# A change to a kernel

A Trainium2 kernel in raw Bass. Each change is traced through the code before it is run; then its result is given, and at the end why.

## The inputs

From the reference program:

~~~python
D_MODEL = 1024
BATCH = 1
SEQ = 256
DEPTH = 2
MIX_WIDTH = D_MODEL
SSD_HEADS = 8
SSD_HEAD_DIM = 64
SSD_INNER = SSD_HEADS * SSD_HEAD_DIM
SSD_GROUPS = 2
SSD_STATE = 128
SSD_CONV = 4
SSD_CHUNK = 256
SSD_XBC = SSD_INNER + 2 * SSD_GROUPS * SSD_STATE
SC_HEADS = 4
SC_HEAD_DIM = 64
SC_WIDTH = SC_HEADS * SC_HEAD_DIM
SC_CONV = 3
NSA_HEADS = 4
NSA_HEAD_DIM = 64
NSA_WIDTH = NSA_HEADS * NSA_HEAD_DIM
NSA_KV = NSA_HEAD_DIM
CMP_BLOCK = 32
CMP_STRIDE = 16
CMP_HIDDEN = 128
SEL_BLOCK = 64
SEL_TOPK = 16
SEL_LOCAL = 2
WINDOW = 512
Q_BLOCK = 128
ROPE_THETA = 10000.0
D_FF = 2752
FFN_CONV = 3
EPS = 1e-6
NEG = -1e30
FORCE = 1e9
IN_SIZES = (SSD_INNER, SSD_XBC, SSD_HEADS, SC_WIDTH, SC_WIDTH, SC_WIDTH, NSA_WIDTH,
            NSA_KV, NSA_KV, NSA_KV, NSA_KV, NSA_KV, NSA_KV, 3 * NSA_HEADS)
N_IN = sum(IN_SIZES)
GRID_W = 64
CTX_LEN = 256
N_MIXERS = 4
N_MOD = 9
D_FF_2 = 2816
ROPE_BASE = 10000.0
ROPE_DIM = 64
NEG_INF = -1e30
MLA_HEADS = 8
MLA_Q_RANK = 512
MLA_NOPE = 128
def setup_inputs(seed=0):
    out = dict(first_inputs(seed))
    for name, value in second_inputs(seed + 1).items():
        if name != "x":
            out[name + "_2"] = value
    return out
def setup_inputs(seed=0):
    import zlib
    import numpy as np
    out = dict(_drawn_inputs(seed))
    spreads = {}
    factors = {'ssd_d': 5.875,
     'ssd_norm_w': 3.509,
     'cmp_k_pos': 8.0,
     'cmp_v_pos': 8.0,
     'ffn_norm_w': 3.17,
     'ffn_conv_b': 3.16,
     'final_norm_w': 2.776,
     'mod_b_2': 2.872,
     'norm_g_2': 8.0,
     'final_norm_g_2': 2.802,
     'mla_q_norm_2': 8.0,
     'mla_kv_norm_2': 8.0,
     'swa_sink_2': 8.0}
    for name, (base, spread) in spreads.items():
        noise = np.random.default_rng([zlib.crc32(name.encode()), seed]).standard_normal(out[name].shape)
        drawn = base * np.exp(spread * noise) if base else spread * noise
        out[name] = jnp.asarray(drawn.astype(out[name].dtype))
    for name, factor in factors.items():
        out[name] = (out[name] * factor).astype(out[name].dtype)
    return out
~~~

## The kernel

This version passes the check below. Parts that the changes do not touch are left out, as marked.

~~~python
from contextlib import ExitStack
import concourse.bass as bass
import numpy as np
from concourse import mybir
F32 = mybir.dt.float32
F32R = mybir.dt.float32r
ALU = mybir.AluOpType
ACT = mybir.ActivationFunctionType
AXX = mybir.AxisListType.X
P = 128
DM = 1024
KD = DM // P
T = 256
# ... lines 14 to 22 left out
CMP_BLOCK, CMP_STRIDE, N_CMP = 32, 16, 15
# ... lines 24 to 30 left out
RAW = 4
HALVES = 2
PANEL = 2048
# ... lines 34 to 37 left out
MOD_PANELS = LAYERS * N_MOD * DM // MODW
# ... lines 39 to 41 left out
for _l in range(LAYERS):
    STAGES += [(f"l{_l}_in", 13, PANEL), (f"l{_l}_out", 4, PANEL), (f"l{_l}_up", FF1_TILES, PANEL),
# ... lines 44 to 50 left out
IN_ORDER = (0, 1, 3, 7, 8, 9, 10, 11, 12, 5, 6, 4)
IN_PANELS = len(IN_ORDER)
MIXED = (6, 4, 5, 0, 1, 2, 3, 7)
# ... lines 54 to 58 left out
SPLIT_AT = {}
for _name, _count, _ in STAGES:
    _order = IN_ORDER if _name.endswith("_in") else DOWN_ORDER if _name == "mla_down" else range(_count)
# ... lines 62 to 64 left out
    for _at in _split:
        SPLIT_AT[_at] = len(SPLIT_AT)
# ... lines 67 to 69 left out
for _name, _steps in ([("l0_down", [*range(0, 14, 2), 13, 15]), ("l1_in", IN_ORDER[5:8:2]), ("l1_out", range(1, 2)),
# ... lines 71 to 79 left out
IN_TWO_GOES = {("l1_in", IN_ORDER[7]), ("l1_out", 1)}
assert all(len(MOD_STEPS[at]) == 1 for at in IN_TWO_GOES)
WHOLE_AFTER = {}
for _l in range(LAYERS):
    WHOLE_AFTER[f"l{_l}_in", IN_ORDER[6]] = [(f"l{_l}_cmp", n) for n in range(2)]
STREAM = ([(name, count, width, True) for name, count, width in STAGES] + [("mod", MOD_PANELS, KD * MODW, False)]
          + [(f"l{l}_cmp", 2, PANEL, False) for l in range(LAYERS)] + [(f"mla_pair{p}", 2, PAIR_W, False) for p in range(4)])
def raws_of(name, n):
    return [(name, 1), (name, 2)] if name.endswith("_in") and n == 1 else [(name, n)]
_mods = {SPLIT_AT[at] + 2: chunks for at, chunks in MOD_STEPS.items()}
ORDER, RAW_AT = [], {}
for (_name, _n), _k in SPLIT_AT.items():
    ORDER += [(n, j, KD * P if n.endswith("_in") and j == 1 else WIDTH[n]) for n, j in raws_of(_name, _n)]
    ORDER += [(n, j, PANEL) for n, j in WHOLE_AFTER.get((_name, _n), ())]
    ORDER += [("mod", g, DM) for g in _mods.get(_k, ())]
# ... lines 95 to 102 left out
    out, at = {}, 0
# ... lines 104 to 107 left out
PARAMS, PARAM_W = table(
# ... lines 109 to 112 left out
    + [("final1", KD), ("cond", KD * 2), ("mod_norm", LAYERS * 3 * KD), ("mod_b", LAYERS * N_MOD * KD),
# ... lines 114 to 119 left out
        self.at = {}
    def take(self, name, n):
        base = self.at.get(name, 0)
        self.at[name] = base + n
# ... lines 124 to 131 left out
def raw_slot(name, n):
    return RAW_AT[name, n] % RAW
def landed_value(name, n):
    return RAW_AT[name, n] // RAW * 16 + 16
def half_used(name, n):
    blocks = (name.endswith("_in") and n == 2) or (name == "swa_qkv" and n in (4, 5)) or ff1_pair(name, n)
    return name.endswith("_in") and n == 1, blocks
def ff1_pair(name, n):
    return name in FF1_UP and n == FF1_TILES - 1
def landed_part(name, n, x):
    first, blocks = half_used(name, n)
    if blocks:
        return x[:, 0:PANEL].rearrange("p (t k c) -> p t k c", t=2, k=KD)[:, :, :, 0:64]
    return x[:, 0:KD * P if first else WIDTH[name]]
def split_part(name, n, x):
    first, blocks = half_used(name, n)
    at = KD * P if (name, n) == raws_of(name, 1)[-1] and name.endswith("_in") else 0
    if blocks:
        return x[:, at:at + KD * P].rearrange("p (k t c) -> p t k c", k=KD, t=2)
    return x[:, 0:KD * P if first else WIDTH[name]]
# ... lines 152 to 158 left out
def half_slot(name, n):
    return SPLIT_AT[name, n] % HALVES
def two_blocks(nc, xT, ctxT, params_d, consts_d, weights, out_d):
    ctx = ExitStack()
    with ctx:
        bytes_at = [nc.sbuf_base + 31 & ~31]
        def sb(name, shape, dt=F32, at=None):
            off = bytes_at[0] if at is None else at
            size = 4 * int(np.prod(shape[1:])) + 31 & ~31
            if at is None:
                bytes_at[0] += size
            assert off + size <= nc.sbuf_usable_end, name
            return nc.alloc_sbuf_tensor_at("sb_" + name, shape, dt, offset=off)
        sems = {}
        def S(name):
            if name not in sems:
                sems[name] = ctx.enter_context(nc.semaphore(name))
            return sems[name]
        raw = [sb(f"raw{s}", [P, PANEL]) for s in range(RAW)]
        w_hi = [sb(f"w_hi{s}", [P, PANEL], F32R) for s in range(HALVES)]
        w_lo = [sb(f"w_lo{s}", [P, PANEL], F32R) for s in range(HALVES)]
        res = sb("res", [P, KD, 2 * T])
        H = bytes_at[0]
        bytes_at[0] += 32768
        h_wide = [sb(f"h_{n}", [P, KD, 2 * T], F32R, at=H + 16384 * i) for i, n in enumerate(("hi", "lo"))]
        h_thin = [sb(f"hx_{n}", [P, KD, T], F32R, at=H + 8192 * i) for i, n in enumerate(("hi", "lo"))]
        raw_in = [sb(f"raw_{n}", [P, KD - 1, RAW_W], F32R, at=H + 16384 + 7232 * i) for i, n in enumerate(("hi", "lo"))]
        ropet = sb("ropet", [P, 2, 2 * T], at=H + 16384)
        cbT = sb("cbT", [P, GROUPS, 384], at=H + 20480)
        tpos = sb("tpos", [P, CMP_BLOCK * N_CMP + 20], at=H + 23552)
        tpos_of = tpos[:, 0:CMP_BLOCK * N_CMP].rearrange("p (c i n) -> p c i n", c=2, i=CMP_BLOCK // 2)
        kvr = sb("kvr", [P, T], at=H + 25600)
        kvv = sb("kvv", [P, T], at=H + 28672)
        sct = sb("sct", [P, 2, T], at=H + 26624)
# ... lines 193 to 202 left out
        cond = sb("cond", [P, 2, DM])
# ... lines 204 to 212 left out
        A = bytes_at[0]
        bytes_at[0] += 12288
        sbS = sb("sbS", [P, 2, 512], at=A)
        sbP = sb("sbP", [P, 2, 512], at=A + 4096)
        sbPT = sb("sbPT", [P, 2, 512], at=A + 8192)
        nP = sb("nP", [P, 2, 2, 512], at=A)
        nPT = sb("nPT", [P, 2, 512], at=A + 8192)
        decays = [sb(f"decays{i}", [P, 2, 384], at=H + at) for i, at in enumerate((16384, 29696))]
        latP = sb("latP", [P, 2, 2, 512], at=A)
        latPT = sb("latPT", [P, 2, 512], at=A + 8192)
        q_scale = sb("q_scale", [P, 3, 4])
        sil = sb("sil", [P, 2, 2 * T], at=A)
        prod = sb("prod", [P, 2 * T], at=A + 4096)
# ... lines 226 to 232 stand in the diff
        swr = sb("swr", [P, 2, 2 * T], at=A)
        nPC = sb("nPC", [P, 2, 2, 16])
        hid_parts = sb("hid_parts", [P, P])
        pick = sb("pick", [P, 2, N_CMP])
# ... lines 237 to 241 left out
        hid = sb("hid", [P, 2, N_CMP])
        kc = sb("kc", [P, 2, N_CMP])
        vc = sb("vc", [N_CMP, 64])
        bank = [ctx.enter_context(nc.psum_tensor(f"bank{b}", [P, 512], F32)) for b in range(8)]
# ... lines 246 to 256 left out
        U, at = region(0, U_TILES, UW)
        xc, at = region(at, 8, T)
        xdt, at = region(at, 2, INNER)
        yss = U[:, 0:4, PAD:UW]
        nsa_y = U[:, 4:6, PAD:UW]
        krq, at = region(at, 4, T)
        tm, at = region(at, 2, TM)
        acsT, at = region(at, T)
        nPCT, at = region(at, 2, P)
        lat_hi = sb("lat_hi", [P, 6, 512], F32R, at=M)
        lat_lo = [sb(f"lat_lo{i}", [P, 3, 512], F32R, at=H + 16384 * i + 10240) for i in range(2)]
        key_rope, at = region(6 * 512, 512)
# ... lines 269 to 279 left out
        sq_q, at = region(KD * 2 * T, 8, T)
        sq_qrot, at = region(at, 8, T)
        sq_k, at = region(at, SWA_KV, 512)
        sq_v, at = region(at, 4, T)
# ... lines 284 to 308 left out
        swa_out_bank = bank[0][:, 0:T]
        def out_bank(m):
            return bank[(0, 2, 3, 4, 5, 6, 0, 2)[m]]
        def in_bank(j):
# ... lines 313 to 319 stand in the diff
        def swa_unit(u):
            return u // 2, u % 2, slice(u % 2 * P, (u % 2 + 1) * P), halves
        def streams(n):
            return [(s, s * T) for s in range(n // T)]
        block = ctx.enter_context(nc.Block())
        @block.sync
        def _(sp):
# ... lines 327 to 329 left out
            for k, (name, n, width) in enumerate(ORDER):
                if (name, n) == ("l0_in", 1):
                    sp.dma_start(params[:, :], params_d).then_inc(S("params_in"), 16)
                if (name, n) == ("l0_in", 2):
# ... lines 334 to 337 left out
                slot = raw_slot(name, n)
# ... lines 339 to 341 left out
                sp.dma_start(raw[slot][:, 0:width], src[:, 0:width]).then_inc(S(f"landed{slot}"), 16)
# ... lines 343 to 363 left out
        def _(pe):
# ... lines 365 to 377 left out
            def panel(name, n):
                pe.wait_ge(S("raw_free"), RAW_AT[raws_of(name, n)[-1]] + 1 + RAW)
                slot = half_slot(name, n)
                return w_hi[slot], w_lo[slot]
            def panel_part(name, n, k):
# ... lines 383 to 388 left out
                slot = half_slot(name, n)
                return w_hi[slot], w_lo[slot]
            def whole(name, n):
                slot = raw_slot(name, n)
                pe.wait_ge(S(f"landed{slot}"), landed_value(name, n))
                return raw[slot]
# ... lines 395 to 446 left out
            def first_panels(name, order, ready, sums, sums_at=4):
                ws = {}
                for s in order:
                    at = slice(s * T, (s + 1) * T)
                    for n in range(2):
# ... lines 452 to 461 left out
                        if s == order[1]:
                            last.then_inc(S("panels_used"), 1)
            def project_by_stream(name, ready):
# ... lines 465 to 467 left out
                for n in range(KD // 2):
                    w = panel(name, n)
                    for s, at in ((0, slice(0, T)), (1, slice(T, 2 * T))) if n == KD // 2 - 1 else ((0, slice(0, 2 * T)),):
                        for t in range(2):
# ... lines 472 to 484 left out
                            if n < KD // 2 - 1:
                                last.then_inc(S("panels_used" if t else "half_panel"), 1)
                            else:
                                last.then_inc(S("panels_used" if s and t else "part_done"), 1)
                return sums
            def down_by_stream(name, mid_base):
# ... lines 491 to 496 left out
                for m in range(KD):
# ... lines 498 to 504 left out
                    last.then_inc(S("panels_used" if m < KD - 2 else "part_done"), 1)
                for m in (KD - 2, KD - 1):
# ... lines 507 to 512 left out
                    last.then_inc(S("panels_used"), 1)
                return sums
            def project(name, N, ready):
                b = take("res_done", KD)
                h = h_of(N)
                for n in range(KD // 2):
                    w = panel(name, n)
                    for t in range(2):
# ... lines 521 to 528 left out
                        last.then_inc(S("panels_used" if t else "half_panel"), 1)
            def down(name, N, mid_base):
# ... lines 531 to 534 left out
                for n in range(KD * per):
# ... lines 536 to 547 left out
                    last.then_inc(S("panels_used"), 1)
            def up(name, count, N, sem, ready=None, first=0):
                b = take(sem, count)
                h = h_of(N)
                for n in range(first, count):
# ... lines 553 to 561 left out
                    last.then_inc(S("panels_used"), 1)
                return b
            def ffn1_raw(l):
# ... lines 565 to 570 left out
                for n in range(FF1_TILES):
# ... lines 572 to 585 left out
                    last.then_inc(S("panels_used"), 1)
            def ffn2_raw(name):
# ... lines 588 to 593 left out
                for n in range(FF2_TILES):
# ... lines 595 to 609 left out
                    last.then_inc(S("panels_used"), 1)
# ... lines 611 to 617 left out
            def mixers(l):
# ... lines 619 to 622 left out
                w = panel(L + "_in", 0)
# ... lines 624 to 628 left out
                last.then_inc(S("panels_used"), 1)
                held = {}
                def in_steps(a, b):
                    for i in range(a, b):
                        j, t, k = i // 16, i // 8 % 2, i % 8
                        if t == k == 0:
                            held[0] = panel(L + "_in", IN_ORDER[j])
                            if j >= 3:
                                pe.wait_ge(S("in_evac"), e + (j if j > 9 else j - 1))
                        last = mm3(in_bank(j)[:, t * T:(t + 1) * T], cols(held[0], (t * KD + k) * P),
                                   both(h, slice(None), k), k == 0, k == KD - 1)
                        if t and k == KD - 1:
                            last.then_inc(S("panels_used"), 1)
                in_steps(16, 56)
# ... lines 643 to 647 left out
                in_steps(56, 72)
# ... lines 649 to 660 left out
                in_steps(72, 96)
# ... lines 662 to 665 left out
                for i in range(CMP_BLOCK // 2):
                    for c in range(2):
                        rows, at = 64 * c + 32 * (i % 2), (16 * c + i) * N_CMP
# ... lines 669 to 671 left out
                def spread_condition(i):
                    if l == 0:
                        pe.wait_ge(S("cond_diag"), 4 * i + 4)
                        if i:
                            pe.wait_ge(S("cond_act"), i)
                        mm(bank[7][:, :], inv[1024][:, :], cond_diag[:, i % 2, :], True, True).then_inc(S("cond_spread"), 1)
                x, d, n0 = 8 * l, 4 * l, 4 * l
                def scores(u):
                    i, _, qs, W = nsa_unit(u)
                    if u == 0:
# ... lines 682 to 688 stand in the diff
                            mm(bank[2 + h2][:, r * W:(r + 1) * W], krq[rows, 2 + i, qs], krq[rows, r ^ h2, 0:W], True, True)
                    mm(compressed(u), krq[:, 2 + i, qs], kc[:, :, :].rearrange("p h n -> p (h n)"), True,
                       True).then_inc(S("nsa_scored"), 1)
                in_steps(96, 100)
                pe.wait_ge(S("hid_copied"), l + 1)
                mm(bank[6][:, P:P + 2 * N_CMP], hid_parts[:, :], pick[:, :, :].rearrange("p c n -> p (c n)"),
                   True, True).then_inc(S("hid_sum"), 1)
                in_steps(100, 108)
                pe.wait_ge(S("hid_ready"), l + 1)
                mm(bank[6][:, 160:160 + N_CMP], par(f"k_w2{l}"), hid[:, 0, :], True, True)
                mm(bank[6][0:N_CMP, 192:256], hid[:, 1, :], par(f"v_w2{l}"), True, True).then_inc(S("cmp_kv"), 1)
                spread_condition(0)
                in_steps(108, 120)
                spread_condition(1)
# ... lines 703 to 716 stand in the diff
                    if g and l == 0:
                        pe.wait_ge(S("cond_act"), 4)
                    B, C = xc[:, 4 + g, :], xc[:, 6 + g, :]
                    mm(bank[6 + g][:, 0:T], B[:, 0:P], C, True, True)
# ... lines 721 to 727 stand in the diff
                        pe.wait_ge(S("ssd_gap"), d + t - 1)
                    for h2, at in enumerate((0, 32)):
                        one = ident[at:at + HEADS, at + 2 * t + h2:at + 2 * t + h2 + 1].to_broadcast([HEADS, P])
                        last = mm(bank[2 + 2 * (t % 2) + h2][:, 0:T], one, acsT[at:at + HEADS, :], True, True)
# ... lines 732 to 742 left out
                def flips(u):
# ... lines 744 to 746 left out
                    else:
                        pe.wait_ge(S("nsa_out"), n0 + u - 1)
                    if u:
                        pe.wait_ge(S("nsa_turned"), n0 + u)
                    else:
                        pe.wait_ge(S("ssd_gap"), d + 4)
                    for h2 in range(2):
                        pe.wait_ge(S("nsa_probs"), 2 * (n0 + u) + h2 + 1)
                        nc.tensor.transpose(bank[6 + u % 2][0:N_CMP, (1 + h2) * P:(2 + h2) * P], nPC[:, u % 2, h2, 0:N_CMP], ident)
# ... lines 756 to 759 left out
                def product(u):
                    _, b, _, _ = nsa_unit(u)
                    pe.wait_ge(S("nsa_turned"), n0 + u + 1)
                    o = bank[6 + u % 2]
                    for h2, rows in enumerate(halves):
                        mm(o[rows, 0:P], vc[:, :], nPCT[0:N_CMP, h2, :], True, False)
# ... lines 766 to 774 left out
                def out_part(n, ks):
                    for t in range(2):
                        for k in ks:
                            if n == t == 0:
                                pe.wait_ge(S("mixed"), m + MIXED.index(k) + 1)
                            last = mm3(out_bank(2 * n + t)[:, 0:T], cols(ws[n], (t * KD + k) * P), both(h, slice(None), k),
                                       k == MIXED[0], k == MIXED[-1])
                        if ks[-1] == MIXED[-1]:
                            last.then_inc(S("panels_used" if t else "half_panel"), 1)
                spread(0)
                in_steps(144, 148)
                spread(1)
                in_steps(148, 152)
                head_pair(0)
                spread(2)
                in_steps(152, 156)
                head_pair(1)
# ... lines 792 to 820 stand in the diff
                for n in (2, 3):
                    ws[n] = panel(L + "_out", n)
                    if n == 3:
                        pe.wait_ge(S("res_done"), r + 2)
                    out_part(n, MIXED)
# ... lines 826 to 842 left out
            for i, n in ((2, 1), (3, 3)):
# ... lines 844 to 849 left out
                last.then_inc(S("panels_used"), 1)
# ... lines 851 to 878 left out
            def pair_keys(p):
# ... lines 880 to 886 left out
                for t in range(2, 4):
# ... lines 888 to 896 left out
                    last.then_inc(S("pair_tile" if t == 2 else "panels_used"), 1)
            def pair_queries(p, scores=None):
# ... lines 899 to 901 left out
                for t in range(4, 7):
                    pair_tile(p, t, w, 4, (t - 4) * 512, 0).then_inc(S("pair_tile" if t < 6 else "panels_used"), 1)
                    if scores and t == 4:
                        scores()
# ... lines 906 to 995 left out
            for n in range(7):
# ... lines 997 to 1039 left out
                last.then_inc(S("panels_used"), 1)
# ... lines 1041 to 1087 left out
        def _(act):
# ... lines 1089 to 1091 left out
            def panel_done(name, n):
                act.wait_ge(S("panels_used"), SPLIT_AT[name, n] + 1)
            def high(name, n):
                before = SPLIT_AT[name, n] - 1
                if before > 0:
                    act.wait_ge(S("panels_used"), before)
                for at in raws_of(name, n):
                    act.wait_ge(S(f"landed{raw_slot(*at)}"), landed_value(*at))
                    last = run(split_part(*at, w_hi[half_slot(name, n)]), landed_part(*at, raw[raw_slot(*at)]), ACT.Copy)
                last.then_inc(S("high"), 1)
            def entry_high(name, n, i):
                slot = raw_slot(name, n)
                if i == 0:
                    act.wait_ge(S("panels_used"), SPLIT_AT[name, n] - 1)
                    act.wait_ge(S(f"landed{slot}"), landed_value(name, n))
                run(k_half(w_hi[half_slot(name, n)], i), k_half(raw[slot], i), ACT.Copy).then_inc(S("high" if i else "entry_high"), 1)
            def sweep(name, count, body, after=None, defer=False, begun=0):
                for n in range(count):
                    def ahead():
                        if n < begun:
                            pass
                        elif n + 2 < count:
                            high(name, n + 2)
                        elif after and (n == count - 2 or not defer):
                            high(after, n + 2 - count)
# ... lines 1117 to 1220 left out
            def project_raw(name, after, gain, shifted=False):
# ... lines 1222 to 1233 left out
                high(after, 1)
# ... lines 1235 to 1243 left out
            def ffn1(l, after):
# ... lines 1245 to 1283 left out
                high(name + "_down", 2)
# ... lines 1285 to 1290 left out
            def down_to_streams(name, after):
# ... lines 1292 to 1316 left out
                high(after, 1)
# ... lines 1318 to 1348 left out
            def ffn2_wide(name, after, shift, **kw):
# ... lines 1350 to 1353 left out
                for m in range(KD - 2):
                    high(name + "_down1", m + 2)
                    tools[0](m)
                enter(after, tools, shift, **kw)
            def mixers(l):
                L = f"l{l}"
                high_input(T)
                high(L + "_in", 1)
                e = take("in_evac", IN_PANELS)
                x = take("xbc_conv", 8)
                def evacuate(j):
                    n = IN_ORDER[j]
                    panel_done(L + "_in", n)
                    src = in_bank(j)[:, :].rearrange("p (a t) -> p a t", a=2)
                    if j == 0:
                        for tb in range(2):
                            last = run(tm[:, tb, :], bank[2 + tb][:, 0:TM], ACT.Copy)
                    elif j == 1:
                        last = run(U[:, U_KCVC:U_KS + 1:2, PAD:UW], src, ACT.Copy)
                    else:
                        last = run(U[:, 2 * n - 2:2 * n, PAD:UW], src, ACT.Silu if j in (7, 8) else ACT.Copy)
                    for t in range(2) if 3 <= j < 7 else ():
                        q = 2 * (j - 3) + t
                        last = run(xc[:, q, :], src[:, t, :], ACT.Identity, scale=par(f"conv_w{l}", 4 * q + 3, 4 * q + 4),
                                   bias=par(f"conv_b{l}", q, q + 1))
                    last.then_inc(S("in_evac"), 1)
                def ahead(j):
                    high(*((L + "_in", IN_ORDER[j + 2]) if j + 2 < IN_PANELS else (L + "_out", j + 2 - IN_PANELS)))
# ... lines 1382 to 1384 left out
                def condition(i):
                    if l == 0:
                        rows = cond[:, :, :].rearrange("p s (q k) -> p s q k", k=KD)
                        act.wait_ge(S("cond_spread"), i + 1)
                        for j in range(4):
                            k, s = divmod(4 * i + j, 2)
                            last = run(rows[:, s, :, k], bank[7][:, j * P:(j + 1) * P], ACT.Silu, scale=float(DM))
                        last.then_inc(S("cond_act"), 1)
                for j in range(6):
                    evacuate(j)
# ... lines 1395 to 1403 left out
                run(hid[:, :, :], bank[6][:, P:P + 2 * N_CMP].rearrange("p (c n) -> p c n", c=2),
# ... lines 1405 to 1408 left out
                evacuate(6)
# ... lines 1410 to 1413 left out
                evacuate(7)
# ... lines 1415 to 1418 left out
                evacuate(8)
                condition(3)
                nc.scalar.preload_act_table(ACT.Exp)
                d, n0 = 4 * l, 4 * l
                def ssd_gap(t):
                    act.wait_ge(S("ssd_spread"), d + t + 1)
                    if t >= 2:
                        act.wait_ge(S("ssd_y"), d + t - 1)
                    for h2 in range(2):
                        hh, p, src = 2 * t + h2, decays[t % 2], bank[2 + 2 * (t % 2) + h2]
                        run(p[:, h2, 0:T], src[:, 0:T], ACT.Relu, bias=acs[:, 0, hh:hh + 1], scale=-1.0)
                        last = run(p[:, h2, T:384], src[:, P:T], ACT.Relu, bias=acs[:, 1, hh:hh + 1], scale=-1.0)
                    last.then_inc(S("ssd_gap"), 1)
                def ssd_exp(t):
                    act.wait_ge(S("ssd_gap"), d + t + 1)
                    p = decays[t % 2][:, :, :]
                    run(p, p, ACT.Exp, scale=-1.0).then_inc(S("ssd_exp"), 1)
                def exps(u):
                    q, W, s = u % 2, nsa_unit(u)[3], stat[:, u % 2, :]
                    act.wait_ge(S("nsa_max"), n0 + u + 1)
                    for h2 in range(2):
                        for r in range(2):
                            p, at = nP[:, q, h2, r * W:(r + 1) * W], 3 * h2 + 1 + r
                            run(p, p, ACT.Exp, bias=s[:, 6 + at:7 + at], scale=0.125, accum_out=s[:, 12 + at:13 + at])
                    for h2 in range(2):
                        p = nPC[:, q, h2, 0:N_CMP]
                        last = run(p, p, ACT.Exp, bias=s[:, 6 + 3 * h2:7 + 3 * h2], scale=0.125)
                    last.then_inc(S("nsa_exp"), 1)
                def copies(u):
                    W = nsa_unit(u)[3]
                    if u:
                        act.wait_ge(S("nsa_prod"), n0 + u)
                    for h2 in range(2):
                        act.wait_ge(S("nsa_flips"), 2 * (n0 + u) + h2 + 1)
                        run(nPT[:, h2, 0:2 * W], bank[4 + h2][:, 0:2 * W], ACT.Copy)
                    run(nPCT[0:N_CMP, :, :], bank[6 + u % 2][0:N_CMP, P:3 * P].rearrange("p (h t) -> p h t", h=2),
                        ACT.Copy).then_inc(S("nsa_turned"), 1)
                def out(u):
                    i, _, qs, _ = nsa_unit(u)
                    act.wait_ge(S("nsa_prod"), n0 + u + 1)
                    run(nsa_y[:, i, qs], bank[6 + u % 2][:, 0:P], ACT.Copy).then_inc(S("nsa_out"), 1)
                def nsa_high(i):
                    act.wait_ge(S("nsa_out"), n0 + 2 * i + 2)
                    run(h_thin[0][:, 6 + i, :], nsa_y[:, i, :], ACT.Copy).then_inc(S("mix_high"), 1)
                square_y, root_y = square_apart(4, lambda k: yss[:, k, :], T, 1)
                def squares(*ks):
# ... lines 1465 to 1484 stand in the diff
                evacuate(10)
                copies(1)
                ahead(10)
                exps(3)
                out(1)
                copies(2)
                run(root_warm[:, :], eps[:, :], ACT.Sqrt)
                evacuate(11)
# ... lines 1493 to 1495 left out
                copies(3)
# ... lines 1497 to 1512 left out
            high("l0_in", 0)
            act.wait_ge(S("norm_sum"), take("norm_sum", 1) + 1)
            run(rstd[:, 0:T], bank[7][:, 0:T], ACT.Sqrt, bias=eps[:, :]).then_inc(S("rms_done"), 1)
            for l in range(LAYERS):
                mixers(l)
                ffn1(l, f"l{l + 1}_in" if l + 1 < LAYERS else "m0a_up0")
# ... lines 1519 to 1523 left out
            high("mla_down", 1)
# ... lines 1525 to 1540 left out
            high("mla_down", 3)
# ... lines 1542 to 1546 left out
            high("mla_pair0", 1)
# ... lines 1548 to 1550 left out
            high("mla_pair0", 0)
# ... lines 1552 to 1554 left out
            def pair_evac(p, tiles):
                qn, qr, qrot, kn, vv = pairs[p % 2]
                dst = [kn[:, 0, :], kn[:, 1, :], vv[:, 0:2, :], vv[:, 2:4, :], qn[:, 0, :], qn[:, 1, :], qr]
                for t in tiles:
# ... lines 1559 to 1566 left out
                    if t == 3 and p < 3:
                        high(f"mla_pair{p + 1}", 1)
                    if t == 6 and p < 3:
                        high(f"mla_pair{p + 1}", 0)
# ... lines 1571 to 1597 left out
            for u in range(16):
# ... lines 1599 to 1608 left out
                if u in (9, 10):
                    high("mla_o", u - 9)
            lat_high(15)
            tools = square_by_stream()
            for n in range(3):
                high(*(("mla_o", n + 2) if n < 2 else ("m0b_up0", 0)))
# ... lines 1615 to 1618 left out
            def swa_panel(n):
# ... lines 1620 to 1629 left out
                if n < 6:
                    high(*(("swa_qkv", n + 2) if n < 5 else ("swa_o", 0)))
# ... lines 1632 to 1663 left out
            high("swa_o", 1)
# ... lines 1665 to 1668 left out
        def _(dve):
# ... lines 1670 to 1672 left out
            def panel_done(name, n):
                dve.wait_ge(S("panels_used"), SPLIT_AT[name, n] + 1)
            def low(name, n):
                dve.wait_ge(S("high"), SPLIT_AT[name, n] + 1)
                s = half_slot(name, n)
                for at in raws_of(name, n):
# ... lines 1679 to 1684 stand in the diff
                else:
                    dve.wait_ge(S("high"), SPLIT_AT[name, n] + 1)
                    dve.wait_ge(S("raw_free"), RAW_AT[name, n] + RAW)
                s = half_slot(name, n)
                V.tensor_tensor(k_half(w_lo[s], i), k_half(raw[raw_slot(name, n)], i), k_half(w_hi[s], i).bitcast(F32),
                                ALU.subtract).then_inc(S("raw_free" if i else "entry_low"), 1)
            def mod_chunk(g):
                if g == 0:
                    dve.wait_ge(S("cond_act"), 4)
                slot = raw_slot("mod", g)
                dve.wait_ge(S(f"landed{slot}"), landed_value("mod", g))
                dve.wait_ge(S("raw_free"), RAW_AT["mod", g] + RAW)
                for s in range(2):
                    link(V.tensor_tensor_reduce(products[:, :], raw[slot][:, 0:DM], cond[:, s, :], 1.0,
# ... lines 1699 to 1704 left out
            def mod_part(name, n, s):
                [g] = MOD_STEPS[name, n]
                slot = raw_slot("mod", g)
                if s == 0:
# ... lines 1709 to 1715 stand in the diff
            def sweep(name, count, body, after=None, defer=False):
                for n in range(count):
                    def ahead():
                        if n + 2 < count:
                            low(name, n + 2)
                        elif after and (n == count - 2 or not defer):
                            low(after, n + 2 - count)
                        if n < count - 1 or not defer:
                            chunks(name, n)
# ... lines 1725 to 1756 left out
            def enter(after, gate_of, gain, shift, landed, first=True, x_done=None, c_half=None):
# ... lines 1758 to 1760 left out
                def add(k, s):
                    at = slice(s * T, (s + 1) * T)
                    landed(k, s)
# ... lines 1764 to 1994 left out
            def project_raw(name, after, gain, gate_of=None, at=None):
# ... lines 1996 to 2003 left out
                def body(n, ahead):
# ... lines 2005 to 2014 left out
                    if (name, 1) in IN_TWO_GOES and 1 <= n <= 2:
                        mod_part(name, 1, n - 1)
# ... lines 2017 to 2048 left out
            def ffn2_wide(name, l, c, after, shift, **kw):
# ... lines 2050 to 2058 left out
                def landed(k, s):
# ... lines 2060 to 2063 left out
                enter(after, (l, c), lambda k, s: mod(shift[0], shift[1] + 1, k, s), shift, landed, **kw)
# ... lines 2065 to 2073 left out
            def mixers(l):
                split_done = low_input(lambda k: par(f"attn_norm{l}", k, k + 1))
                low(f"l{l}_in", 1)
                e = take("in_evac", IN_PANELS)
                dve.wait_ge(S("norm_split"), split_done)
                V.memset(tpos[:, CMP_BLOCK * N_CMP:], 0.0)
# ... lines 2080 to 2083 left out
                def conditions(first, end):
                    for i in range(first, end):
                        if i >= 8 and i % 4 == 0:
                            dve.wait_ge(S("cond_spread"), i // 4 - 1)
                        V.tensor_scalar(cond_diag[:, i // 4 % 2, i % 4 * P:(i % 4 + 1) * P], ident, par("cond", i, i + 1),
                                        None, ALU.mult).then_inc(S("cond_diag"), 1)
# ... lines 2090 to 2124 left out
                def keys():
# ... lines 2126 to 2128 left out
                    if l == 0:
                        parts = ident.rearrange("p (c j n) -> p c j n", c=2, j=2)
                        V.memset(kc[:, :, :], 0.0)
                        V.tensor_tensor(pick[:, :, :], parts[:, :, 0, 0:N_CMP], parts[:, :, 1, 0:N_CMP], ALU.add)
# ... lines 2133 to 2140 left out
                    for c, kv in enumerate((kvr, kvv)):
                        tok = kv[:, :].rearrange("p (n j) -> p j n", j=CMP_STRIDE)
                        for half in range(2):
                            i = slice(8 * half, 8 * half + 8)
                            ps = par(f"pos{l}", 16 * c, 16 * c + 16)[:, i].unsqueeze(2).to_broadcast([P, 8, N_CMP])
                            ins = V.tensor_tensor(tpos_of[:, c, i, :], tok[:, 0:CMP_STRIDE:2, half:half + N_CMP], ps,
# ... lines 2147 to 2168 left out
                def in_low(j):
                    low(f"l{l}_in", IN_ORDER[j])
                def in_mod(j):
                    chunks(f"l{l}_in", IN_ORDER[j])
                dt_biased()
                in_low(2)
                in_low(3)
                dt_soft()
                in_low(4)
                keys()
                in_low(5)
                queries()
                conv(0)
                in_low(6)
# ... lines 2183 to 2191 left out
                in_low(7)
# ... lines 2193 to 2198 left out
                for h2, rows in enumerate(halves):
                    V.tensor_copy(kc[rows, h2, :], bank[6][rows, 160:160 + N_CMP])
                V.tensor_copy(vc[:, :], bank[6][0:N_CMP, 192:256]).then_inc(S("kv_ready"), 1)
# ... lines 2202 to 2204 left out
                in_low(8)
# ... lines 2206 to 2209 left out
                d, n0 = 4 * l, 4 * l
# ... lines 2211 to 2214 left out
                def maxes(u):
                    dve.wait_ge(S("nsa_scored"), n0 + u + 1)
                    s, q, b, W = stat[:, u % 2, :], u % 2, u % 2, nsa_unit(u)[3]
                    for h2 in range(2):
                        for r in range(2):
                            at = 3 * h2 + 1 + r
                            V.tensor_tensor_reduce(nP[:, q, h2, r * W:(r + 1) * W], bank[2 + h2][:, r * W:(r + 1) * W],
                                                   causal[:, b, 0:W], 1.0, -3e38, ALU.add, ALU.max, s[:, at:at + 1])
                    for h2 in range(2):
                        ins = V.tensor_tensor_reduce(nPC[:, q, h2, 0:N_CMP], compressed(u)[:, N_CMP * h2:N_CMP * h2 + N_CMP],
                                                     cadd[:, b, 0:N_CMP], 1.0, -3e38, ALU.add, ALU.max, s[:, 3 * h2:3 * h2 + 1])
                    link(ins)
                    V.tensor_scalar(s[:, 6:12], s[:, 0:6], -0.125, None, ALU.mult).then_inc(S("nsa_max"), 1)
                def probs(u):
                    dve.wait_ge(S("nsa_exp"), n0 + u + 1)
                    s, q, W = stat[:, u % 2, :], u % 2, nsa_unit(u)[3]
                    i, b, _, _ = nsa_unit(u)
                    for h2 in range(2):
                        p = nPC[:, q, h2, 0:N_CMP]
                        ins = V.tensor_tensor_reduce(p, p, keep[:, b, 0:N_CMP], 1.0, 0.0, ALU.mult, ALU.add,
                                                     s[:, 12 + 3 * h2:13 + 3 * h2])
                    link(ins)
                    low_sum = s[:, 12:18].rearrange("p (h r) -> p h r", h=2)[:, :, 0]
                    link(V.tensor_scalar(low_sum, low_sum, 1e-20, None, ALU.max))
                    link(V.reciprocal(s[:, 18:24], s[:, 12:18]))
                    link(V.tensor_tensor(s[:, 24:30], s[:, 18:24], gate[:, b, 6 * i:6 * i + 6], ALU.mult))
                    for h2 in range(2):
                        p = nPC[:, q, h2, 0:N_CMP]
                        V.tensor_scalar(p, p, s[:, 24 + 3 * h2:25 + 3 * h2], None, ALU.mult)
                        for r in range(2):
                            p, at = nP[:, q, h2, r * W:(r + 1) * W], 25 + 3 * h2 + r
                            ins = V.tensor_scalar(p, p, s[:, at:at + 1], None, ALU.mult)
                        ins.then_inc(S("nsa_probs"), 1)
# ... lines 2248 to 2251 left out
                def mats(t):
                    dve.wait_ge(S("ssd_exp"), d + t + 1)
                    p = decays[t % 2][:, :, :]
                    c = cbT[:, t // 2, :].unsqueeze(1).to_broadcast([P, 2, 384])
                    V.tensor_tensor(p, p, c, ALU.mult).then_inc(S("ssd_mat"), 1)
                def out(t):
                    dve.wait_ge(S("ssd_y"), d + t + 1)
                    link(V.scalar_tensor_tensor(yss[:, t, :], xc[:, t, :], par(f"d_skip{l}", t, t + 1),
                                                bank[6 + t % 2][:, 0:T], ALU.mult, ALU.add))
                    V.tensor_tensor(yss[:, t, :], yss[:, t, :], U[:, U_Z + t, PAD:UW], ALU.mult).then_inc(S("ssd_out"), 1)
                def mixed_low(n):
                    src, k = (sct[:, n, :], 4 + n) if n < 2 else (nsa_y[:, n - 2, :], 4 + n)
                    dve.wait_ge(S("mix_high"), 4 * l + (2, 3, 1, 4)[n])
                    V.tensor_tensor(h_thin[1][:, k, :], src, h_thin[0][:, k, :].bitcast(F32),
# ... lines 2266 to 2271 stand in the diff
                    V.tensor_tensor(xdt[:, tb, :].rearrange("p (h d) -> p h d", h=HEADS),
                                    bank[4 + tb][:, :].rearrange("p (h d) -> p h d", h=HEADS), d8,
                                    ALU.mult).then_inc(S("xdt_ready"), 1)
                decay_scores(0)
# ... lines 2276 to 2316 stand in the diff
                                    ALU.subtract).then_inc(S("mixed"), 1)
                mixed_low(3)
                low(f"l{l}_out", 1)
                project_raw(f"l{l}_out", f"l{l}_up", lambda k: par(f"ffn_norm{l}", k, k + 1), at=out_bank)
# ... lines 2321 to 2325 left out
            low("l0_in", 0)
# ... lines 2327 to 2329 left out
            for l in range(LAYERS):
                mixers(l)
                ffn1(l, f"l{l + 1}_in" if l + 1 < LAYERS else "m0a_up0")
# ... lines 2333 to 2409 left out
            def landed(k, s):
# ... lines 2411 to 2414 left out
            enter("m0b_up0", (0, 5), lambda k, s: mod(0, 7, k, s), (0, 6), landed, first=False)
# ... lines 2416 to 2511 left out
        at, w = CONSTS[name]
# ... lines 2513 to 2540 left out
def kernel(**inputs):
# ... lines 2542 to 2546 left out
        at, w = PARAMS[name]
# ... lines 2548 to 2551 left out
    mods = a["mod_w_2"].reshape(LAYERS, KD, P, N_MOD * DM // MODW, MODW).transpose(0, 3, 2, 1, 4).reshape(
# ... lines 2553 to 2555 left out
    for l in range(LAYERS):
# ... lines 2557 to 2562 left out
        w[f"l{l}_in"] = np.concatenate([tmw[None], pair_panels(t)])
# ... lines 2564 to 2639 left out
~~~

## The check

Each version is built for the chip and then run in the instruction-level simulator with its race detector on. The run must end, and the outputs must be finite and agree with the reference within bounds. A version can fail by a data race, a semaphore race, a deadlock, NaN or inf, wrong values, a read of memory that it has not written, or a refusal by the build. The simulator fills memory that was never written with NaN and refuses most reads of bytes that still belong to an earlier tile.

## Change 1, to the kernel above

~~~diff
--- before.py
+++ after.py
@@ -226,7 +226,8 @@
         ucv = sb("ucv", [P, 2, 2, 2 + T], at=A + 6144)
         products = sb("products", [P, DM], at=A + 6144)
         raw_end = [sb(f"raw_end_{n}", [P, RAW_W], F32R, at=A + 6144 + 2048 * i) for i, n in enumerate(("hi", "lo"))]
-        cond_diag = sb("cond_diag", [P, 2, 512], at=A + 4096)
+        cond_diag = sb("cond_diag", [P, 2, 512], at=H + 16384)
+        products_in = sb("products_in", [P, DM], at=H + 16384)
         cva = sb("cva", [P, 2, 2, T], at=H)
         raw_last = [sb(f"raw_last_{n}", [P, T], F32R, at=H + 4096 + 1024 * i) for i, n in enumerate(("hi", "lo"))]
         swS = sb("swS", [P, 2, 2, 512], at=A)
@@ -313,7 +314,7 @@
             return bank[(j + 1) % 2 if j < 9 else 0]
         halves = (slice(0, 64), slice(64, P))
         def compressed(u):
-            return bank[1][:, 0:2 * N_CMP] if u else bank[2][:, T:T + 2 * N_CMP]
+            return bank[6][:, 384:384 + 2 * N_CMP] if u else bank[2][:, T:T + 2 * N_CMP]
         def nsa_unit(u):
             i, b = u // 2, u % 2
             return i, b, slice(b * P, (b + 1) * P), (b + 1) * P
@@ -682,7 +683,7 @@
                         pe.wait_ge(S("kv_ready"), l + 1)
                     else:
                         pe.wait_ge(S("nsa_max"), n0 + u)
-                    if u == 1:
+                    if u == 2:
                         pe.wait_ge(S("ssd_gap"), d + 3)
                     for r in range(2):
                         for h2, rows in enumerate(halves):
@@ -703,14 +704,17 @@
                 in_steps(120, 132)
                 scores(0)
                 spread_condition(2)
-                in_steps(132, 144)
-                spread_condition(3)
+                in_steps(132, 136)
+                scores(1)
+                in_steps(136, 140)
                 pe.wait_ge(S("xbc_ready"), x + 4)
                 pe.wait_ge(S("acs_ready"), l + 1)
                 for tb in range(2):
                     for t in range(4):
                         last = nc.tensor.transpose(bank[4 + tb][:, t * P:(t + 1) * P], xc[:, t, tb * P:(tb + 1) * P], ident)
                     last.then_inc(S("x_turned"), 1)
+                in_steps(140, 144)
+                spread_condition(3)
                 pe.wait_ge(S("xbc_ready"), x + 8)
                 pe.wait_ge(S("kv_ready"), l + 1)
                 for g in range(GROUPS):
@@ -721,7 +725,7 @@
                     mm(bank[6 + g][:, T:384], B[:, P:T], C[:, P:T], True, True).then_inc(S("cb_ready"), 1)
                 def spread(t):
                     if t == 0:
-                        pe.wait_ge(S("nsa_max"), n0 + 1)
+                        pe.wait_ge(S("nsa_max"), n0 + 2)
                     elif t == 1:
                         pe.wait_ge(S("xdt_ready"), 2 * l + 2)
                     else:
@@ -792,29 +796,29 @@
                 spread(3)
                 in_steps(156, 160)
                 head_pair(2)
-                scores(1)
                 in_steps(160, 162)
                 head_pair(3)
                 flips(0)
+                scores(2)
                 in_steps(162, 166)
-                scores(2)
                 product(0)
-                in_steps(166, 176)
+                in_steps(166, 175)
                 flips(1)
                 scores(3)
-                in_steps(176, 182)
+                in_steps(175, 181)
                 product(1)
                 flips(2)
-                in_steps(182, 188)
+                in_steps(181, 185)
                 product(2)
-                in_steps(188, 192)
-                pe.wait_ge(S("nsa_max"), n0 + 4)
+                in_steps(185, 188)
                 norm(4, T, 512, o=1)
                 flips(3)
+                in_steps(188, 192)
                 product(3)
                 ws[0] = panel(L + "_out", 0)
                 pe.wait_ge(S("in_evac"), e + IN_PANELS)
-                out_part(0, MIXED)
+                out_part(0, MIXED[:3])
+                out_part(0, MIXED[3:])
                 ws[1] = panel(L + "_out", 1)
                 out_part(1, MIXED)
                 pe.wait_ge(S("nsa_out"), n0 + 4)
@@ -1465,20 +1469,27 @@
                     for k in ks:
                         act.wait_ge(S("ssd_out"), d + k + 1)
                         square_y(k)
-                exps(0)
-                ssd_gap(0)
-                ssd_exp(0)
-                ssd_gap(1)
-                ssd_exp(1)
-                ahead(8)
+                for t in range(2):
+                    ssd_gap(t)
+                    ssd_exp(t)
+                if l:
+                    ahead(8)
+                else:
+                    exps(0)
                 ssd_gap(2)
                 ssd_exp(2)
-                evacuate(9)
+                if l:
+                    evacuate(9)
+                    exps(0)
                 ssd_gap(3)
                 ssd_exp(3)
+                if l == 0:
+                    evacuate(9)
+                exps(1)
+                copies(0)
+                if l == 0:
+                    act.wait_ge(S("high"), SPLIT_AT["l0_in", IN_ORDER[10]] + 1)
                 ahead(9)
-                copies(0)
-                exps(1)
                 out(0)
                 exps(2)
                 squares(0, 1, 2, 3)
@@ -1679,6 +1690,12 @@
                     dve.wait_ge(S("raw_free"), RAW_AT[at] + RAW)
                     V.tensor_tensor(split_part(*at, w_lo[s]), landed_part(*at, raw[raw_slot(*at)]),
                                     split_part(*at, w_hi[s]).bitcast(F32), ALU.subtract).then_inc(S("raw_free"), 1)
+            def high(name, n):
+                dve.wait_ge(S("panels_used"), SPLIT_AT[name, n] - 1)
+                for at in raws_of(name, n):
+                    dve.wait_ge(S(f"landed{raw_slot(*at)}"), landed_value(*at))
+                    last = V.tensor_copy(split_part(*at, w_hi[half_slot(name, n)]), landed_part(*at, raw[raw_slot(*at)]))
+                last.then_inc(S("high"), 1)
             def entry_low(name, n, i):
                 if i == 0:
                     dve.wait_ge(S("entry_high"), ENTERED[name, n])
@@ -1709,7 +1726,8 @@
                     dve.wait_ge(S(f"landed{slot}"), landed_value("mod", g))
                 else:
                     dve.wait_ge(S("raw_free"), RAW_AT["mod", g] + RAW)
-                link(V.tensor_tensor_reduce(products[:, :], raw[slot][:, 0:DM], cond[:, s, :], 1.0,
+                out = products_in if name.endswith("_in") else products
+                link(V.tensor_tensor_reduce(out[:, :], raw[slot][:, 0:DM], cond[:, s, :], 1.0,
                                             par("mod_b", g, g + 1), ALU.mult, ALU.add, modT[:, g, s:s + 1]))
                 if s:
                     dve.sem_inc(S("raw_free"), 1)
@@ -2266,6 +2284,7 @@
                                     ALU.subtract).then_inc(S("mixed"), 1)
                 maxes(0)
                 in_low(9)
+                maxes(1)
                 for tb in range(2):
                     dve.wait_ge(S("x_turned"), 2 * l + tb + 1)
                     d8 = dt.rearrange("p (b h) -> p b h", b=2)[:, tb, :].unsqueeze(2).to_broadcast([P, HEADS, 64])
@@ -2276,41 +2295,44 @@
                 decay_scores(1)
                 if l:
                     mod_part("l1_in", IN_ORDER[7], 0)
+                    mats(0)
+                    mod_part("l1_in", IN_ORDER[7], 1)
+                    mats(1)
+                    out(0)
+                    in_low(10)
+                    mats(2)
+                    out(1)
                 else:
-                    probs(0)
-                mats(0)
-                if l:
-                    mod_part("l1_in", IN_ORDER[7], 1)
-                mats(1)
-                in_low(10)
-                out(0)
-                mats(2)
-                out(1)
-                if l:
-                    probs(0)
+                    high("l0_in", IN_ORDER[10])
+                    mats(0)
+                    in_low(10)
+                    mats(1)
+                    out(0)
+                    out(1)
+                    mats(2)
+                probs(0)
                 mats(3)
                 out(2)
-                maxes(1)
                 out(3)
                 maxes(2)
+                probs(1)
                 in_low(11)
-                probs(1)
                 probs(2)
                 maxes(3)
                 short_conv(0)
+                probs(3)
                 short_conv(1)
-                probs(3)
                 low(f"l{l}_out", 0)
                 mixed_low(2)
                 short_gate(0)
                 short_gate(1)
                 rms(4, T)
+                mixed_low(0)
+                mixed_low(1)
                 y2 = take("ssd_high", 4)
                 for k in range(4):
                     V.scalar_tensor_tensor(yss[:, k, :], yss[:, k, :], par(f"ssd_norm{l}", k, k + 1), rstd[:, 0:T],
                                            ALU.mult, ALU.mult).then_inc(S("ssd_scaled"), 1)
-                mixed_low(0)
-                mixed_low(1)
                 for k in range(4):
                     dve.wait_ge(S("ssd_high"), y2 + k + 1)
                     V.tensor_tensor(h_thin[1][:, k, :], yss[:, k, :], h_thin[0][:, k, :].bitcast(F32),
~~~

### Trace

1. Diff hunk by hunk.
- `cond_diag` moves to H+16384. New `products_in`, [P, 1024] F32, is 4096 bytes at H+16384.
- `compressed(u)` for u>0 moves from `bank[1]` to `bank[6][:, 384:414]`.
- The `ssd_gap` wait in `scores` moves from u==1 to u==2.
- PE: `scores(1)` goes before the x transposes, which now come before steps 140 to 144. `spread(0)` waits `nsa_max` n0+2. The later scores, flips and products are regrouped, and the `nsa_max` n0+4 wait before `norm` is dropped.
- ACT: `exps`, `ahead`, `evacuate(9)` and `copies(0)` are reordered by layer. For l==0 there is a wait on `high` in place of `ahead(8)`.
- DVE: a new `high` writes `w_hi` and increments `high`. `mod_part` picks `products_in` for names ending in `_in`. DVE: `maxes(1)`, `probs(1)` and `probs(3)` move earlier, and `mixed_low(0/1)` go before the scaling.

2. Does the DVE `high` make `high` ambiguous? In layer 0 the queue runs `in_low(9)`, which waits for `high` >= SPLIT_AT(j=9)+1, so every ACT increment up to j=9 has arrived. DVE then adds one. ACT waits for that value before `ahead(9)` adds the next. The two writers of the semaphore are ordered by `act.wait_ge(S("high"), SPLIT_AT["l0_in", IN_ORDER[10]] + 1)`.

3. Is the `w_hi` slot free for it? `V.tensor_copy` waits for `panels_used` >= SPLIT_AT-1, so PE has finished the panel two back, which has the same slot modulo 2. `in_low(10)` comes after `mats(0)` and itself waits for the new `high` value, so the read-after-write on DVE is covered. A copy from F32 in SBUF to F32R in SBUF is a plain VectorE operation.

4. Can that path hang? DVE waits for panel j=8, whose steps 128 to 143 PE finishes after the transposes. The transposes need `xbc_ready` x+4 and `acs_ready`. No printed line makes j=8 wait on a DVE instruction behind the new `high`. PE reaches j=9 at step 144 and needs `in_evac` e+8, given by `evacuate(7)`, before the changed ACT section. Panel 10 at step 160 needs e+10, given by `evacuate(9)`. In layer 0 that follows `ssd_exp(3)`, whose `spread(3)` is issued before step 156. No cycle shows.

5. `scores(1)` between steps 135 and 136. Step 135 closes the t=0 group of `in_bank(8)`, bank 1. Scores go to banks 2, 3 and 6, so the open bank is untouched. The wait `nsa_max` n0+1 protects banks 2 and 3 from `maxes(0)`. The later spread into bank 2 waits for n0+2. By addresses this is sound.

6. Bank 6, however, is shared. `maxes(1)` reads `bank[6][:, 384:414]` on DVE. PE goes on to `mm(bank[6 + g][:, 0:T], ...)` for g=0, with waits `xbc_ready` x+8 and `kv_ready` l+1 only. The `nsa_max` n0+2 wait stands later, in `spread(0)`. The columns are disjoint, but the bank and all quadrants are the same. The Trainium skill's PSUM page says that a TensorE write and a VectorE access in one bank and quadrant at once collide even on disjoint columns, and that guarding must be by bank. Similarly, `flips(0)` signals ACT, whose `copies(0)` reads `bank[6][0:N_CMP, P:3 * P]`, while PE follows at once with `scores(2)` into bank 6. That call waits for `nsa_max` n0+2 and `ssd_gap` d+3, neither of which reports that `copies(0)` finished. `product(0)` then writes bank 6 with `nsa_turned` n0+1, while `maxes(2)` may still be reading. These are possible bank conflicts.

7. Next, the SBUF bytes of `products_in`: H+16384 to H+20480. What else lives there? `decays = [... at=H + at ... enumerate((16384, 29696))]` gives `decays[0]`, [P, 2, 384], 3072 bytes, H+16384 to H+19456. The first 3072 bytes of `products_in` are exactly `decays[0]`. The old `products` at A+6144 had no overlap with it.

8. Are both live together? In layer 1 the DVE order is `maxes(1)`, the xdt products, `decay_scores(1)`, `mod_part("l1_in", IN_ORDER[7], 0)`, `mats(0)`, `mod_part("l1_in", IN_ORDER[7], 1)`, `mats(1)`. The name ends in `_in`, so both calls write all of `products_in[:, 0:1024]`. `[g] = MOD_STEPS[name, n]` and the assertion over `IN_TWO_GOES` show that there is precisely one chunk, so the calls are not empty.

9. First call against ACT. `ssd_gap(0)` writes `decays[0]` after `ssd_spread` d+1. PE issues `spread(0)` once `nsa_max` is n0+2 and its earlier work is done. DVE gives that value in `maxes(1)`, before the xdt products. The first `mod_part` waits only for the landed raw tile. No semaphore puts it before `ssd_gap(0)` or after it: ACT may write gaps or exponentials while DVE writes products. `mats(0)` waits for `ssd_exp` d+1, but comes behind `mod_part` and protects only its own read.

10. Second call against PE. `mats(0)` multiplies `decays[0]` in place and increments `ssd_mat`, which hands it to PE for `head_pair(0)`. The next DVE instruction is the second `mod_part`. Its s==1 wait is `raw_free` at `RAW_AT["mod", g] + RAW`, about raw slots and nothing about `ssd_y`. It overwrites `decays[0]` with weight products while PE can be reading the matrices. The waits inside `head_pair` are left out, but a PE wait for `ssd_mat` cannot make DVE hold back. Even the printed reuse guard, `act.wait_ge(S("ssd_y"), d + t - 1)` for t>=2, is on ACT. So write and read are unordered, and on a late PE the values would be wrong too.

11. Does `cond_diag` at the same base have the same trouble? It is used only for l==0. `condition(3)` stands in front of the ACT `ssd_gap(0)` and waits for `cond_spread` 4, so its PE reads are over before ACT overwrites the region. This one closes.

12. Moving `mixed_low(0/1)` ahead of the scaling keeps its `mix_high` waits. The mixed order for PE is (6, 4, 5, 0, ...), which the new order still matches.

13. Weighing. The overlap of `products_in` with `decays[0]` is in printed offsets, and its accesses on DVE, ACT and PE lack an ordering semaphore in layer 1. It needs no reliance on bank rules. The bank 6 sharing is a second fault of the same class, possibly met first in layer 0. Wrong values could follow, but the race detector should report an unordered pair first. The forecast is a data race.

Verdict before the run: it fails with a data race (chance of passing: 4 in 100).

### Result

The version failed with a data race.

~~~text
PsumBankConflict: PSUM bank conflict (core 0): PE WRITE(bank6) and the earlier DVE READ(bank6) both use PSUM bank 6, partitions 0-31, and nothing orders them: the earlier instruction is DVE instruction #144 and engine PE is only synchronized with DVE instructions through #132.
Prior Instruction I-19110 : DVE TENSOR_TENSOR_REDUCE_ADD_MAX out=[dt.float32@sb_nPC_112_set+48:[[64, 128], [1, 15]], dt.float32@sb_stat_115_set+35:[[64, 128], [1, 1]]] in=[dt.float32@bank6_set+399:[[512, 128], [1, 15]], dt.float32@sb_consts_75_set+2704:[[3266, 128], [1, 15]], -300000000000000000000000000000000000000, 1] isa_opcode=174 verify=True op_name=TENSOR_TENSOR_REDUCE_ADD_MAX rd1_en=True subdim=0 shape=CustomDveShape.TTSS imm2=0.0 row=1 perf_max=0 stateful=False 
Current Instruction I-1781 :  PE Matmult wait:S[kv_ready]>=1 out=[dt.float32@bank6_set:[[512, 128], [1, 256]]] in=[dt.float32@sb_mid_71_set+7752:[[11264, 128], [1, 256]], dt.float32@sb_mid_71_set+7240:[[11264, 128], [1, 128]]] start_tensor_calc=True stop_tensor_calc=True tile_size=(128, 128) tile_position=(0, 0) 
~~~

## Trying a fix

Step 6: DVE #144 is `maxes(1)` reading `bank6`+399, PE's `Matmult` is the g=0 product, synchronized only through #132. It needs `nsa_max`; bank 2 frees u=2 from bank 6, and u=3 needs waits both ways. Steps 7 to 10 stand: `products_in` belongs over idle `nPT`.

~~~diff
--- before.py
+++ after.py
@@ -228,5 +228,5 @@
         raw_end = [sb(f"raw_end_{n}", [P, RAW_W], F32R, at=A + 6144 + 2048 * i) for i, n in enumerate(("hi", "lo"))]
         cond_diag = sb("cond_diag", [P, 2, 512], at=H + 16384)
-        products_in = sb("products_in", [P, DM], at=H + 16384)
+        products_in = sb("products_in", [P, DM], at=A + 8192)
         cva = sb("cva", [P, 2, 2, T], at=H)
         raw_last = [sb(f"raw_last_{n}", [P, T], F32R, at=H + 4096 + 1024 * i) for i, n in enumerate(("hi", "lo"))]
@@ -315,5 +315,5 @@
         halves = (slice(0, 64), slice(64, P))
         def compressed(u):
-            return bank[6][:, 384:384 + 2 * N_CMP] if u else bank[2][:, T:T + 2 * N_CMP]
+            return bank[6][:, 384:384 + 2 * N_CMP] if u % 2 else bank[2][:, T:T + 2 * N_CMP]
         def nsa_unit(u):
             i, b = u // 2, u % 2
@@ -718,4 +718,5 @@
                 pe.wait_ge(S("xbc_ready"), x + 8)
                 pe.wait_ge(S("kv_ready"), l + 1)
+                pe.wait_ge(S("nsa_max"), n0 + 2)
                 for g in range(GROUPS):
                     if g and l == 0:
@@ -805,7 +806,9 @@
                 in_steps(166, 175)
                 flips(1)
+                pe.wait_ge(S("nsa_out"), n0 + 1)
                 scores(3)
                 in_steps(175, 181)
                 product(1)
+                pe.wait_ge(S("nsa_max"), n0 + 4)
                 flips(2)
                 in_steps(181, 185)
~~~

`maxes(1)` and `maxes(3)` finish before PE writes bank 6 again, and `out(0)` before `scores(3)`. Each wait names work whose PE input is already issued, so no cycle appears. `copies(0)` writes `nPT` only after `probs(0)`, which follows both `mod_part` calls. The risk is a left-out scratch tile over A+8192, or a hidden order on ACT that `mixed_low(0)` before the scaling upsets. The printed evidence favours a pass. Chance of passing: 72 in 100.

The patched version passed the check.

The pass confirms that the five edits together leave no reported fault; none was tested alone, and the patched version was not run on a chip. The patch cures the fault. It gives up bank 6 for u=2, and PE waits for `maxes(1)`, `out(0)` and `maxes(3)` at earlier points than in the version that failed. The added wait for `nsa_max` n0+2 could instead have replaced the `kv_ready` wait ahead of the g loop, since `scores(0)` has already waited for `kv_ready`. That no left-out tile clashes at A+8192 was a guess.

## Why change 1 failed

Accesses by two engines to one PSUM bank and 32-partition quadrant have to be ordered, whichever columns are used; this is the Trainium skill's rule on its PSUM page. Here both accesses cover all four quadrants. In the kernel before the change `compressed(1)` was in `bank[1]` and `scores(1)` came later, between `head_pair(2)` and `head_pair(3)`, so `kv_ready` covered the DVE reads of bank 6 printed just ahead of the g=0 write, the `kc` and `vc` copies.

The page adds that such a meeting raises `PSUM_COLLISION` and that the reader mostly gets wrong data. A chip would be harmed whenever the two overlap in time; not run.

The trace in hindsight. Step 6 decided it: it names the very pair, with `kv_ready` as the insufficient wait. Step 13 ranked it behind the `products_in` overlap, though it allowed that the bank fault might be met first; the message shows the bank fault in layer 0.

Step 6 missed the pairs of u=3 in bank 6: `scores(3)` could write while `out(0)` read, and `flips(2)` could write while `maxes(3)` read. The second and third added waits order these.

Step 11 closed `cond_diag` without looking at `ropet`, which shares H+16384; the patched version keeps that placement and passes. Step 10 rested partly on the left-out `head_pair` lines.

The patched version lacks the fault of steps 7 to 10, since `products_in` is at A+8192, outside `decays[0]`. It also lacks step 6's `scores(2)` conflicts in bank 6, since `compressed(2)` is in `bank[2]`. Neither was reported by a run.

To carry over. When a PSUM region moves into another bank, or an access to it moves in the program, list every access that another engine makes to the same quadrants of that bank, in any column. Check that a wait orders each of them against the moved access, and that existing waits count it and not only the old accesses.
